# A change to a kernel

A Trainium2 kernel in raw Bass. Each change is traced through the code before it is run; then its result is given, and at the end why.

## The inputs

From the reference program:

~~~python
D_MODEL = 1024
BATCH = 1
SEQ = 256
DEPTH = 2
N_MIXERS = 4
D_FF = 2816
NORM_EPS = 1e-6
ROPE_THETA = 500000.0
ROPE_FRACTION = 4
BLOCK = 128
NEG_INF = -1e30
SWA_HEADS = 16
SWA_KV_HEADS = 2
SWA_HEAD_DIM = 64
SWA_WINDOW = 128
GDN_HEADS = 8
GDN_HEAD_DIM = 128
GDN_CONV = 4
GDN_CHUNK = 64
SSD_D_INNER = 2 * D_MODEL
SSD_HEAD_DIM = 64
SSD_HEADS = SSD_D_INNER // SSD_HEAD_DIM
SSD_GROUPS = 4
SSD_STATE = 128
SSD_CONV = 4
SSD_CHUNK = 128
DIL_PATTERN = ((128, 1), (512, 4), (2048, 16))
DIL_HEADS = 16
DIL_KV_HEADS = 4
DIL_HEAD_DIM = 64
kernel_name = "hybrid_interleaved_swa_gdn_ssd_dilated"
~~~

The reference program's inputs, by name, type and shape:

~~~text
x: float32 [1, 256, 1024]
positions: int32 [1, 256]
l0_norms: float32 [6, 1024]
l0_ffn_w_in: float32 [2, 1024, 5632]
l0_ffn_w_out: float32 [2, 2816, 1024]
a_w_in: float32 [1024, 1280]
a_b_in: float32 [1280]
a_sinks: float32 [16]
a_w_out: float32 [1024, 1024]
l1_norms: float32 [6, 1024]
l1_ffn_w_in: float32 [2, 1024, 5632]
l1_ffn_w_out: float32 [2, 2816, 1024]
b_w_in: float32 [1024, 4112]
b_conv_w: float32 [4, 3072]
b_A_log: float32 [8]
b_dt_bias: float32 [8]
b_norm: float32 [128]
b_w_out: float32 [1024, 1024]
l2_norms: float32 [6, 1024]
l2_ffn_w_in: float32 [2, 1024, 5632]
l2_ffn_w_out: float32 [2, 2816, 1024]
c_w_in: float32 [1024, 5152]
c_conv_w: float32 [4, 3072]
c_conv_b: float32 [3072]
c_dt_bias: float32 [32]
c_A_log: float32 [32]
c_D: float32 [32]
c_norm: float32 [2048]
c_w_out: float32 [2048, 1024]
l3_norms: float32 [6, 1024]
l3_ffn_w_in: float32 [2, 1024, 5632]
l3_ffn_w_out: float32 [2, 2816, 1024]
d_w_in: float32 [1024, 4608]
d_w_out: float32 [1024, 1024]
~~~

## The kernel

This version passes the check below. Parts that the changes do not touch are left out, as marked.

~~~python
from contextlib import ExitStack
import numpy as np
import concourse.bass as bass
from concourse import mybir
F32 = mybir.dt.float32
F32R = mybir.dt.float32r
I32 = mybir.dt.int32
ALU = mybir.AluOpType
ACT = mybir.ActivationFunctionType
AX = mybir.AxisListType
P = 128
D = 1024
KT = D // P
TT = 2
S = TT * P
DFF = 2816
EPS = 1e-6
FC = 256
STEPS = DFF // FC
SLOTS = 3
UNIT = 2048
NH, KVH, DH = 16, 2, 64
GQ = NH // KVH
QC, QKVC = NH * DH, (NH + 2 * KVH) * DH
ROT = DH // 4
HALF = ROT // 2
NEG = -1e30
GH, GD = 8, 128
HG = 4
NG = GH // HG
TAPS = 4
CT = 3 * GH
LEVELS = 7
STAGES = ["ffn", "swa", "ffn", "ffn", "gdn", "ffn"]
UNITS = {"ffn": 3 * STEPS, "swa": 9, "gdn": 21}
INPUTS = {"ffn": 1, "swa": 2, "gdn": 2}
UBASE = [sum(UNITS[s] for s in STAGES[:n]) for n in range(len(STAGES) + 1)]
TBASE = [sum(INPUTS[s] for s in STAGES[:n]) for n in range(len(STAGES) + 1)]
TOTAL = UBASE[-1]
FFN_OF = {n: i for i, n in enumerate(n for n, s in enumerate(STAGES) if s == "ffn")}
COEF = [0.5, 1.0, 0.5, 0.5, 1.0, 0.5]
CHUNKS = {1: (1024, "k"), 2: (1536, "k"), 3: (0, "q"), 4: (512, "q"), 5: (2048, "v"), 6: (2560, "v"),
          7: (3072, "z"), 8: (3584, "z")}
PROJ_UNITS = 17
TWO_PI = 2 * np.pi
PI_BELOW = 3.1415925
def build(nc, x, positions, l0_norms, l0_ffn_w_in, l0_ffn_w_out, a_w_in, a_b_in, a_sinks, a_w_out,
# ... lines 48 to 51 left out
    with ExitStack() as ctx:
        def sb(name, shape, dt=F32):
            return ctx.enter_context(nc.sbuf_tensor(name, shape, dt))
        def sem(name):
            return ctx.enter_context(nc.semaphore(name))
# ... lines 57 to 64 left out
        xg = sb("x_gained", [P, TT, D])
# ... lines 66 to 79 left out
        sink = sb("sinks", [P, NH])
        nsink = sb("minus_sinks", [P, NH])
        nm = sb("minus_rowmax", [P, TT, NH])
        rl = sb("row_sums", [P, TT, NH])
        es = sb("exp_sink", [P, TT, NH])
# ... lines 85 to 91 left out
        small = sb("gdn_small", [P, 20, TT, GH])
        PS = ctx.enter_context(nc.psum_tensor("banks", [P, 8, 512], F32))
        def view(at, *shape):
            n = int(np.prod(shape))
            v = arena[:, at:at + n]
            if len(shape) == 2:
                v = v.rearrange("p (a b) -> p a b", a=shape[0])
            if len(shape) == 3:
                v = v.rearrange("p (a b c) -> p a b c", a=shape[0], b=shape[1])
            return v
# ... lines 102 to 106 left out
        kT = view(3072, KVH, S)
        qT = view(3584, NH // 2, S)
        sc = view(5632, 2, 384)
# ... lines 110 to 112 left out
        smask = view(9600, 384)
# ... lines 114 to 128 left out
        NM = view(15360, 2, 512)
# ... lines 130 to 134 left out
        ov = [khat[:, 0, :], vb[:, 0, :]]
# ... lines 136 to 145 left out
        w_hi, w_lo, w_used = sem("w_hi"), sem("w_lo"), sem("w_used")
        ident_built, tables = sem("ident_built"), sem("tables_built")
        xg_ready, xT_ps, xT_hi, xT_lo = sem("xg_ready"), sem("xT_psum"), sem("xT_hi"), sem("xT_lo")
# ... lines 149 to 155 left out
        trig, dve_trig, cw_ps, cw_done = sem("trig"), sem("angles"), sem("conv_w_psum"), sem("conv_w")
        sp_ready, qkv_ready, rope_ready = sem("swa_proj"), sem("qkv_ready"), sem("rope_ready")
        sT_ps, sT_done = sem("qkT_psum"), sem("qkT_done")
        s_ready, s_masked, p_ready = sem("scores_ready"), sem("scores_masked"), sem("probs_ready")
        pT_ps, pT_done, pv_done = sem("probsT_psum"), sem("probsT_done"), sem("pv_done")
        snk_in, es_done, den_done = sem("sink_arg"), sem("exp_sink_done"), sem("den_done")
# ... lines 162 to 180 left out
        osq, oss_done, ro_done = sem("o_squared"), sem("o_sumsq"), sem("o_scale")
        def own(eng, s):
            n = [0]
            def link(ins, wait=True):
                n[0] += 1
                ins.then_inc(s, 1)
                if wait:
                    eng.wait_ge(s, n[0])
                return n[0]
            return link
        def tile_done(eng, t, first, n, used):
            if t == 0:
                eng.wait_ge(first, n)
            else:
                eng.wait_ge(w_used, used)
        def bc(ap, n):
            return ap.unsqueeze(2).to_broadcast([P, ap.shape[1], n])
        def rows(ap, n):
            return ap.unsqueeze(1).to_broadcast([P, n, ap.shape[1]])
        def heads(ap, n=HG):
            return ap.rearrange("p (h d) -> p h d", h=n)
        block = ctx.enter_context(nc.Block())
        @block.sync
        def _(sp):
            def slot(u, c, halves):
                if not (isinstance(u, int) and u < SLOTS):
                    sp.wait_ge(w_lo, u - SLOTS + 1)
                for dst, src in halves(raw[:, c % SLOTS, :]):
                    sp.dma_start(dst, src).then_inc(raw_in[c % SLOTS], 16)
            def up(w, j, k0):
                v = w.rearrange("(k p) (s n) -> p k s n", p=P, s=2)
                at = bass.ds(j * FC, FC)
                return lambda r: [(r.rearrange("p (k s n) -> p k s n", k=4, s=2)[:, :, s, :], v[:, k0:k0 + 4, s, at])
                                  for s in range(2)]
            def down(w, r0):
                return lambda r: [(r[:, k * D:(k + 1) * D], w[bass.ds(r0 + k * P, P), :]) for k in range(2)]
            def block(w, k0, nk, c0, nc_):
                v = w.rearrange("(k p) n -> p k n", p=P)
                h = nk // 2
                return lambda r: [(r[:, q * h * nc_:(q + 1) * h * nc_].rearrange("p (k n) -> p k n", k=h),
                                   v[:, k0 + q * h:k0 + (q + 1) * h, c0:c0 + nc_]) for q in range(2)]
            def ffn(base, wi, wo):
                slot(base, 0, up(wi, 0, 0))
                slot(base + 1, 1, up(wi, 0, 4))
                with sp.Fori(1, STEPS) as j:
                    slot(base + j * 3 - 1, 2, up(wi, j, 0))
                    slot(base + j * 3, 0, up(wi, j, 4))
                    slot(base + j * 3 + 1, 1, down(wo, j * FC - FC))
                slot(base + 3 * STEPS - 1, 2, down(wo, (STEPS - 1) * FC))
# ... lines 230 to 252 left out
        def _(pool):
            link = own(pool, pool_own)
            def gain_load(g):
                src = (l0_norms if g < 6 else l1_norms)[g % 6]
                pool.dma_start(gain[:, g % 2, :], src.partition_broadcast(P)).then_inc(gain_in[g % 2], 16)
            def select(v, op, fill, base, pattern, mult):
                link(pool.affine_select(out=v, in_=v, compare_op=op, fill=fill, base=base, pattern=pattern,
                                        channel_multiplier=mult))
# ... lines 261 to 287 left out
            def power(out, src, scale, shift, n, final=None):
                v = pwv[:, 0:n]
                link(pool.tensor_scalar(v, src, scale, shift, ALU.mult, ALU.add))
                ins = pool.tensor_tensor(out if final is None else v, v, mhalf[:, 0:n], ALU.pow)
                if final is not None:
                    link(ins)
                    ins = pool.tensor_scalar(out, v, final, None, ALU.mult)
                return ins
            def rope_group(t, c0, nh):
                v = qkv[:, t, c0:c0 + nh * DH].rearrange("p (h d) -> p h d", h=nh)
                x1, x2 = v[:, :, 0:HALF], v[:, :, HALF:ROT]
                tm = [rope[:, i, 0:nh * HALF].rearrange("p (h d) -> p h d", h=nh) for i in range(4)]
                c, s = rows(cs[:, t, :], nh), rows(sn[:, t, :], nh)
                pool.tensor_tensor(tm[0], x1, c, ALU.mult)
                pool.tensor_tensor(tm[1], x2, s, ALU.mult)
                pool.tensor_tensor(tm[2], x2, c, ALU.mult)
                link(pool.tensor_tensor(tm[3], x1, s, ALU.mult))
                pool.tensor_tensor(x1, tm[0], tm[1], ALU.subtract)
                return pool.tensor_tensor(x2, tm[2], tm[3], ALU.add)
            def swa():
                pool.wait_ge(trig, 1)
                for g, (c0, nh) in enumerate([(QC, KVH), (0, GQ), (512, GQ)]):
                    for t in range(TT):
                        pool.wait_ge(qkv_ready, 2 * g + t + 1)
                        ins = rope_group(t, c0, nh)
                        if g == 0:
                            link(ins)
                            src = qkv[:, t, QC:QC + P].rearrange("p (k d) -> p k d", k=KVH)
                            for dup in range(2):
                                dst = kdup[:, t, :].rearrange("p (k u d) -> p k u d", k=KVH, u=2)[:, :, dup, :]
                                ins = pool.tensor_copy(dst, src)
                                if dup == 0:
                                    link(ins)
                        ins.then_inc(rope_ready, 1)
                        pool.wait_ge(rope_ready, 2 * g + t + 1)
                pool.wait_ge(s_masked, 2 * NH)
                pool.tensor_tensor(es[:, :, :], nm[:, :, :], rows(sink[:], TT), ALU.add).then_inc(snk_in, 1)
                pool.wait_ge(es_done, 1)
                pool.tensor_tensor(rl[:, :, :], rl[:, :, :], es[:, :, :], ALU.add).then_inc(den_done, 1)
            sm = [small[:, i, :, :] for i in range(20)]
            def fl(i):
                return small[:, i, :, :].rearrange("p t h -> p (t h)")
            def gdn():
# ... lines 331 to 333 left out
                link(pool.tensor_scalar(sm[2], a_, 0.0, -2.0, ALU.max, ALU.mult))
                pool.tensor_tensor(sm[2], a_, sm[2], ALU.add).then_inc(gate_arg, 1)
                pool.wait_ge(gate_exp, 3)
                link(pool.tensor_scalar(sm[4], sm[4], 1.0, None, ALU.add))
                pool.tensor_scalar(sm[5], sm[3], 1.0, None, ALU.add).then_inc(gate_u, 1)
                pool.wait_ge(gate_u, 1)
                link(pool.tensor_scalar(sm[6], sm[5], -1.0, None, ALU.add))
# ... lines 341 to 347 left out
                def decays():
                    pool.wait_ge(gc_done, 2)
                    pool.tensor_tensor(sm[10], sm[10], sm[9], ALU.subtract).then_inc(gdl, 1)
                    pool.wait_ge(gdl, 1)
                    pool.tensor_scalar(sm[13], sm[9], -1.0, None, ALU.mult).then_inc(gdl, 1)
# ... lines 353 to 402 left out
            def base_of_next(n, kind):
                if kind == "gdn":
                    pool.wait_ge(c3["r1"], NG)
                pool.wait_ge(gain_in[0], 16 * (n + 2))
                pool.wait_ge(gain_in[1], 16 * (n + 1))
                pool.tensor_tensor(gpair[kind], gain[:, 0, :], gain[:, 1, :], ALU.mult).then_inc(base_ready, 1)
                pool.wait_ge(xT_ps, 4 * TBASE[n + 1])
                for t in range(TT):
                    pool.tensor_tensor(xg[:, t, :], xs[:, t, :], gain[:, 0, :], ALU.mult).then_inc(base_ready, 1)
# ... lines 412 to 440 left out
        def _(act):
# ... lines 442 to 445 left out
            act.dma_start(bias, a_b_in.partition_broadcast(P)).then_inc(const_in, 16)
            act.dma_start(sink[:], a_sinks.partition_broadcast(P)).then_inc(const_in, 16)
            act.dma_start(alog[:], b_A_log.partition_broadcast(P)).then_inc(const_in, 16)
            act.dma_start(dtb[:], b_dt_bias.partition_broadcast(P)).then_inc(const_in, 16)
            act.dma_start(nrm[:], b_norm.partition_broadcast(P)).then_inc(const_in, 16)
            act.dma_start(cwr[0:TAPS * CT, :], b_conv_w.rearrange("t (c p) -> (t c) p", p=P)).then_inc(const_in, 16)
            def hi(u, c, n=UNIT):
                if isinstance(u, int) and u >= total:
                    return
                third = (u - c % 3) // 3 if isinstance(u, int) else None
                act.wait_ge(raw_in[c % 3], 32 * (third + 1))
                if u >= SLOTS:
                    act.wait_ge(w_used, u - SLOTS + 1)
                act.activation(whi[:, c % 3, 0:n], raw[:, c % 3, 0:n], ACT.Copy).then_inc(w_hi, 1)
            def hi_loop(base, j, c):
                act.wait_ge(raw_in[c % 3], j * 32 + 32 * (base // 3 + c // 3 + 1))
                act.wait_ge(w_used, j * 3 + (base + c - SLOTS + 1))
                act.activation(whi[:, c % 3, :], raw[:, c % 3, :], ACT.Copy).then_inc(w_hi, 1)
            def turned(ti, m):
                t, h = divmod(m, 2)
                act.wait_ge(xT_ps, 4 * ti + m + 1)
                act.activation(xh[:, 4 * h:4 * h + 4, t * P:(t + 1) * P], heads(PS[:, 6 + h, :]),
                               ACT.Copy).then_inc(xT_hi, 1)
            def square_y(n, t):
                tile_done(act, t, y_ready, n + 1, UBASE[n + 1])
                act.wait_ge(xsq, TT * n + t + 1)
                act.activation(junk[:, t, :].rearrange("p (a b) -> p a b", a=2), PS[:, 2 * t:2 * t + 2, :],
                               ACT.Square, accum_out=yss[:, t:t + 1]).then_inc(ysq, 1)
            def enter(n):
                ti = TBASE[n]
                if n:
# ... lines 477 to 482 left out
                    act.activation(junk[:, 0, :].rearrange("p (a b) -> p a b", a=2), PS[:, 0:2, :], ACT.Copy,
                                   scale=yrs[:, 0:1]).then_inc(ys_done, 1)
                else:
                    hi(0, 0)
# ... lines 487 to 501 left out
                def silu(j):
                    for t in range(TT):
                        if t == 0:
                            act.wait_ge(h_ready, j + (STEPS * f + 1))
                        elif isinstance(j, int):
                            act.wait_ge(w_used, base + (3 * j + 1 if j else 2))
                        else:
                            act.wait_ge(w_used, j * 3 + (base + 1))
                        act.activation(sg[:, t, :], PS[:, 4 + t, 0:FC], ACT.Silu,
                                       scale=rstd[:, t:t + 1]).then_inc(silu_done, 1)
                def turn(j, high=hTh[:, :, :]):
                    act.wait_ge(hT_ps, j + (STEPS * f + 1))
                    act.activation(high.rearrange("p k s -> p (k s)"), PS[:, 6, :], ACT.Copy).then_inc(hT_hi, 1)
# ... lines 515 to 535 left out
            def swa(n):
                base = UBASE[n]
                hi(base + 3, 3)
                hi(base + 4, 4)
                hi(base + 5, 5)
                hi(base + 6, 6)
                def turn(e):
                    act.wait_ge(sT_ps, e + 1)
                    if e == 0:
                        act.activation(kT.rearrange("p k s -> p (k s)"), PS[:, 6, :], ACT.Copy).then_inc(sT_done, 1)
                    else:
                        act.activation(qT[:, 2 * e - 2:2 * e, :].rearrange("p k s -> p (k s)"),
                                       PS[:, 6 + e % 2, :], ACT.Copy).then_inc(sT_done, 1)
                turn(0)
                hi(base + 7, 7)
                turn(1)
                turn(2)
                for h in range(NH):
                    if h == 2:
                        turn(3)
                        turn(4)
                    act.wait_ge(s_masked, 2 * h + 2)
                    if h >= 3:
                        act.wait_ge(pT_ps, h - 2)
                    act.activation(pr[:, h % 3, 0:P], sc[:, h % 2, 0:P], ACT.Exp, scale=-1.0,
                                   bias=nm[:, 0, h:h + 1], accum_out=rl[:, 0, h:h + 1])
                    act.activation(pr[:, h % 3, P:384], sc[:, h % 2, P:384], ACT.Exp, scale=-1.0,
                                   bias=nm[:, 1, h:h + 1], accum_out=rl[:, 1, h:h + 1]).then_inc(p_ready, 1)
                act.wait_ge(snk_in, 1)
                act.activation(es[:, :, :], es[:, :, :], ACT.Exp).then_inc(es_done, 1)
                for m in range(4):
                    turned(TBASE[n] + 1, m)
                for c in range(8, 10):
                    hi(base + c, c)
            def gdn(n):
                base = UBASE[n]
                def f(i):
                    return small[:, i, :, :]
                hi(base + 3, 3)
                act.wait_ge(rstd_ready, n + 1)
                for s in range(1, PROJ_UNITS):
                    c = s // 2
                    if s % 2 == 0 and c <= 6:
                        for t in range(TT):
# ... lines 580 to 582 left out
                            act.activation(stage[:, t, :], PS[:, (0 if c % 2 else 2) + t, :], ACT.Copy,
                                           scale=rstd[:, t:t + 1]).then_inc(ch_evac, 1)
                    elif s % 2 == 0:
                        for t in range(TT):
# ... lines 587 to 661 left out
                for t in range(TT):
                    act.wait_ge(c3["o0"] if t == 0 else c3["o1"], NG)
                    act.activation(kbTv[:, t, :], ov[t], ACT.Square).then_inc(osq, 1)
                for m in range(4):
                    turned(TBASE[n] + 1, m)
# ... lines 667 to 674 left out
        def _(pe):
            def mm3(dst, sh, sl, wh, wl, start, stop):
                pe.matmul(dst, sh, wh, start=start, stop=False)
                pe.matmul(dst, sh, wl, start=False, stop=False)
                return pe.matmul(dst, sl, wh, start=False, stop=stop)
            def turn_x(ti, m):
                t, h = divmod(m, 2)
                pe.wait_ge(xg_ready, 4 * ti + m + 1)
                if m >= 2:
                    pe.wait_ge(xT_lo, 4 * ti + m - 1)
                for k in range(4):
                    last = pe.transpose(PS[:, 6 + h, k * P:(k + 1) * P],
                                        xg[:, t, (4 * h + k) * P:(4 * h + k + 1) * P], ident[:])
                last.then_inc(xT_ps, 1)
            def wide(c, t, bank, ncol, nk, k0, start, stop, ks=None):
                wh = whi[:, c % 3, 0:nk * ncol].rearrange("p (k n) -> p k n", k=nk)
                wl = wlo[:, c % 3, 0:nk * ncol].rearrange("p (k n) -> p k n", k=nk)
                for k in ks or range(nk):
                    tok = slice(t * P, (t + 1) * P)
                    last = mm3(bank, xh[:, k0 + k, tok], xl[:, k0 + k, tok], wh[:, k, :], wl[:, k, :],
                               start and k == 0, stop and k == nk - 1)
                return last
            def down(c, t, sh, sl, start, stop, ks=(0, 1)):
                for k in ks:
                    tok = slice(t * P, (t + 1) * P)
                    for h in range(2):
                        cols = slice(k * D + h * 512, k * D + h * 512 + 512)
                        pe.matmul(PS[:, 2 * t + h, :], sh[:, k, tok], whi[:, c % 3, cols],
                                  start=start and k == 0, stop=False)
                        pe.matmul(PS[:, 2 * t + h, :], sh[:, k, tok], wlo[:, c % 3, cols], start=False, stop=False)
                    for h in range(2):
                        cols = slice(k * D + h * 512, k * D + h * 512 + 512)
                        last = pe.matmul(PS[:, 2 * t + h, :], sl[:, k, tok], whi[:, c % 3, cols],
                                         start=False, stop=stop and k == 1)
                return last
            def begin(n):
                ti = TBASE[n]
                if n == 0:
                    turn_x(ti, 0)
                turn_x(ti, 1)
                pe.wait_ge(w_lo, UBASE[n] + 1)
                pe.wait_ge(xT_lo, 4 * ti + 1)
            def turn_next(n):
                if n + 1 < len(stages):
                    turn_x(TBASE[n + 1], 0)
            def ffn(n):
                f, base, ti = FFN_OF[n], UBASE[n], TBASE[n]
                def up(c, t, k0):
                    return wide(c, t, PS[:, 4 + t, :], 512, 4, k0, k0 == 0, k0 == 4)
                def turn(j):
                    pe.wait_ge(g_done, j * 2 + (2 * STEPS * f + 2))
                    for k in range(2):
                        for t in range(TT):
                            last = pe.transpose(PS[:, 6, k * S + t * P:k * S + (t + 1) * P],
                                                gated[:, t, k * P:(k + 1) * P], ident[:])
                    last.then_inc(hT_ps, 1)
                def up_step(j):
                    pe.wait_ge(w_lo, j * 3 + base)
                    for t in range(TT):
                        pe.wait_ge(g_done, j * 2 + (2 * STEPS * f + t - 1))
                        last = up(2, t, 0)
                    last.then_inc(w_used, 1)
                    turn(j - 1)
                    pe.wait_ge(w_lo, j * 3 + (base + 1))
                    up(0, 0, 4).then_inc(h_ready, 1)
                    up(0, 1, 4).then_inc(w_used, 1)
                def step(j, first):
                    up_step(j)
                    pe.wait_ge(w_lo, j * 3 + (base + 2))
                    pe.wait_ge(hT_lo, j + STEPS * f)
                    for t in range(TT):
                        last = down(1, t, hTh, hTl, first, False)
                    last.then_inc(w_used, 1)
                def first_tile():
                    up(0, 0, 0)
                    pe.wait_ge(w_lo, base + 2)
                    pe.wait_ge(xT_lo, 4 * ti + 2)
                    wide(1, 0, PS[:, 4, :], 512, 4, 4, False, False, (0, 1))
                    turn_x(ti, 2)
                    wide(1, 0, PS[:, 4, :], 512, 4, 4, False, True, (2, 3)).then_inc(h_ready, 1)
                    turn_x(ti, 3)
# ... lines 756 to 759 left out
                pe.wait_ge(xT_lo, 4 * ti + 4)
                up(1, 1, 4).then_inc(w_used, 1)
                step(1, True)
                with pe.Fori(2, STEPS - 1) as j:
# ... lines 764 to 772 left out
                pe.wait_ge(hT_lo, STEPS * f + j + 1)
                down(2, 0, lasth, lastl, False, True).then_inc(y_ready, 1)
                down(1, 1, hTh, hTl, False, False).then_inc(w_used, 1)
                down(2, 1, lasth, lastl, False, True, (0,))
                turn_next(n)
                down(2, 1, lasth, lastl, False, True, (1,)).then_inc(w_used, 1)
            def out_proj(n, c0):
                base, ti = UBASE[n], TBASE[n] + 1
                def part(i, t, ks=(0, 1)):
                    pe.wait_ge(xT_lo, 4 * ti + 2 * t + (1 if i < 2 else 2))
                    return down(c0 + i, t, xh[:, 2 * i:2 * i + 2, :], xl[:, 2 * i:2 * i + 2, :], i == 0, i == 3,
                                ks)
                pe.wait_ge(xg_ready, 4 * ti + 4)
                turn_x(ti, 0)
                turn_x(ti, 1)
                for i in range(2):
                    pe.wait_ge(w_lo, base + c0 + i + 1)
                    part(i, 0)
                    if i == 0:
                        turn_x(ti, 2)
                        turn_x(ti, 3)
                    part(i, 1).then_inc(w_used, 1)
                pe.wait_ge(w_lo, base + c0 + 3)
                part(2, 0)
                pe.wait_ge(w_lo, base + c0 + 4)
                part(3, 0).then_inc(y_ready, 1)
                part(2, 1).then_inc(w_used, 1)
                part(3, 1, (0,))
                turn_next(n)
                part(3, 1, (1,)).then_inc(w_used, 1)
            def swa(n):
                base, ti = UBASE[n], TBASE[n]
                vcol = QC + P
                def turn_q(e):
                    for i in range(2):
                        for t in range(TT):
                            pair = 2 * e - 2 + i
                            last = pe.transpose(PS[:, 6 + e % 2, i * S + t * P:i * S + (t + 1) * P],
                                                qkv[:, t, pair * P:(pair + 1) * P], ident[:])
                    last.then_inc(sT_ps, 1)
                kvbank = [PS[:, 4 + t, 0:2 * P] for t in range(TT)]
                begin(n)
                wide(0, 0, kvbank[0], 2 * P, KT, 0, True, False, range(4))
                pe.wait_ge(xT_lo, 4 * ti + 2)
                wide(0, 0, kvbank[0], 2 * P, KT, 0, False, True, range(4, KT)).then_inc(sp_ready, 1)
                pe.wait_ge(w_lo, base + 2)
                pe.wait_ge(ys_done, n)
# ... lines 820 to 822 left out
                turn_x(ti, 3)
                pe.wait_ge(xT_lo, 4 * ti + 3)
                wide(0, 1, kvbank[1], 2 * P, KT, 0, True, False, range(4))
                pe.wait_ge(xT_lo, 4 * ti + 4)
                wide(0, 1, kvbank[1], 2 * P, KT, 0, False, True, range(4, KT)).then_inc(w_used, 1)
                wide(1, 1, PS[:, 1, :], 512, 4, 0, True, False).then_inc(w_used, 1)
                for c in range(2, 5):
                    chunk, h = divmod(c - 1, 2)
# ... lines 831 to 833 left out
                    last = wide(c, 0, PS[:, 2 * chunk, :], 512, 4, 4 * h, h == 0, h == 1)
                    if h:
                        last.then_inc(sp_ready, 1)
                    wide(c, 1, PS[:, 2 * chunk + 1, :], 512, 4, 4 * h, h == 0, h == 1).then_inc(w_used, 1)
                    if c == 3:
                        pe.wait_ge(rope_ready, 2)
                        for kv in range(KVH):
                            for t in range(TT):
# ... lines 842 to 844 left out
                        pe.wait_ge(const_in, 16 * 7)
                        pe.transpose(PS[:, 7, 0:TAPS * CT], cwr[0:TAPS * CT, :],
                                     ident[0:TAPS * CT, 0:TAPS * CT]).then_inc(cw_ps, 1)
                pe.wait_ge(rope_ready, 4)
                pe.wait_ge(cw_done, 1)
                turn_q(1)
                pe.wait_ge(sT_done, 1)
                turn_q(2)
                for step in range(NH + 3):
                    if step == 2:
                        pe.wait_ge(rope_ready, 6)
                        pe.wait_ge(sT_done, 2)
                        turn_q(3)
                        pe.wait_ge(sT_done, 3)
                        turn_q(4)
                    h = step
                    if h < NH:
                        pair, po, kv = h // 2, (h % 2) * DH, h // GQ
                        pe.wait_ge(sT_done, 3 if h < GQ else 5)
                        if h < 2:
                            pe.wait_ge(qkv_ready, 6)
                        else:
                            pe.wait_ge(s_masked, 2 * (h - 1))
                        q, k = qT[po:po + DH, pair, :], kT[po:po + DH, kv, :]
                        pe.matmul(PS[:, h % 2, 0:P], q[:, 0:P], k[:, 0:P], start=True, stop=True)
                        pe.matmul(PS[:, h % 2, P:384], q[:, P:S], k, start=True, stop=True).then_inc(s_ready, 1)
                    g = step - 2
                    if 0 <= g < NH:
                        pe.wait_ge(p_ready, g + 1)
                        if g >= 2:
                            pe.wait_ge(pT_done, g - 1)
# ... lines 876 to 880 left out
                    if g >= 0:
                        pe.wait_ge(pT_done, g + 1)
                        if g == 0:
                            pe.wait_ge(sT_done, 5)
                        kv = g // GQ
                        v = slice(vcol + kv * DH, vcol + (kv + 1) * DH)
                        at = slice((g % GQ) * DH, (g % GQ + 1) * DH)
                        pe.matmul(PS[:, 4 + kv, at], pT[:, g % 2, 0:P], qkv[:, 0, v], start=True, stop=True)
                        pe.matmul(PS[:, 6 + kv, at], pT[:, g % 2, P:2 * P], qkv[:, 0, v], start=True, stop=False)
                        pe.matmul(PS[:, 6 + kv, at], pT[:, g % 2, 2 * P:384], qkv[:, 1, v],
                                  start=False, stop=True).then_inc(pv_done, 1)
                out_proj(n, 5)
            def gdn(n):
                base, ti = UBASE[n], TBASE[n]
                g_flat = small[:, 8, :, :].rearrange("p t h -> p (t h)")
                def col(i):
                    return slice(i * P, (i + 1) * P)
                def four(bank, lhs, rhs, start=True):
                    for i in range(HG):
                        last = pe.matmul(PS[:, bank, col(i)], lhs(i), rhs(i), start=start, stop=True)
                    return last
                def turn_chunk(c):
                    pe.wait_ge(ch_evac, 2 * c)
                    if c > 1:
                        pe.wait_ge(conv_done, 4 * (c - 1))
                    for i in range(4):
                        for t in range(TT):
                            at = (i % 2) * S + t * P
                            last = pe.transpose(PS[:, 6 + i // 2, at:at + P], stage[:, t, col(i)], ident[:])
                        if i % 2:
                            last.then_inc(fT_ready, 1)
# ... lines 912 to 1074 left out
        def _(dve):
            link = own(dve, dve_own)
            def lo(u, c):
                if isinstance(u, int) and u >= total:
                    return
                dve.wait_ge(w_hi, u + 1)
                dve.tensor_tensor(wlo[:, c % 3, :], raw[:, c % 3, :], whi[:, c % 3, :], ALU.subtract).then_inc(w_lo, 1)
            def turned(ti, m):
                t, h = divmod(m, 2)
                dve.wait_ge(xT_hi, 4 * ti + m + 1)
                at = (slice(None), slice(4 * h, 4 * h + 4), slice(t * P, (t + 1) * P))
                dve.tensor_tensor(xl[at], heads(PS[:, 6 + h, :]), xh[at], ALU.subtract).then_inc(xT_lo, 1)
            def scaled(n, t, g, out, h):
                dve.wait_ge(yrs_ready, TT * n + t + 1)
                return link(dve.scalar_tensor_tensor(out=out, in0=PS[:, 2 * t + h, :], scalar=yrs[:, t:t + 1],
                                                     in1=g[:, h * 512:h * 512 + 512], op0=ALU.mult, op1=ALU.mult),
                            wait=False)
# ... lines 1092 to 1120 left out
            def next_input(n, t):
                dve.wait_ge(base_ready, 3 * (n + 1))
                if t:
                    dve.wait_ge(xg_ready, 4 * TBASE[n + 1] + 2)
                made = [scaled(n, t, gpair[stages[n]], tmp[:, h, :], h) for h in range(2)]
                for h in range(2):
                    cols = slice(h * 512, h * 512 + 512)
                    dve.wait_ge(dve_own, made[h])
                    dve.tensor_tensor(xg[:, t, cols], tmp[:, h, :], xg[:, t, cols], ALU.add).then_inc(xg_ready, 1)
# ... lines 1130 to 1169 left out
                def mul(j):
                    for t in range(TT):
                        dve.wait_ge(silu_done, j * 2 + (2 * STEPS * f + t + 1))
                        dve.scalar_tensor_tensor(out=gated[:, t, :], in0=PS[:, 4 + t, FC:2 * FC],
                                                 scalar=rstd[:, t:t + 1], in1=sg[:, t, :],
                                                 op0=ALU.mult, op1=ALU.mult).then_inc(g_done, 1)
                def turn(j, high=hTh[:, :, :], low=hTl[:, :, :]):
                    dve.wait_ge(hT_hi, j + (STEPS * f + 1))
                    flat = "p k s -> p (k s)"
                    dve.tensor_tensor(low.rearrange(flat), PS[:, 6, :], high.rearrange(flat),
                                      ALU.subtract).then_inc(hT_lo, 1)
# ... lines 1181 to 1197 left out
            def swa(n):
                base = UBASE[n]
                scale = -DH ** -0.5
                def rows_out(g, bank, c0, nc_, used):
                    for t in range(TT):
                        tile_done(dve, t, sp_ready, g + 1, used)
                        dve.scalar_tensor_tensor(out=qkv[:, t, c0:c0 + nc_], in0=PS[:, bank(t), 0:nc_],
                                                 scalar=rstd[:, t:t + 1], in1=bias[:, c0:c0 + nc_],
                                                 op0=ALU.mult, op1=ALU.add).then_inc(qkv_ready, 1)
                dve.wait_ge(rstd_ready, n + 1)
                rows_out(0, lambda t: 4 + t, QC, QKVC - QC, base + 1)
                lo(base + 3, 3)
                lo(base + 4, 4)
                rows_out(1, lambda t: t, 0, 512, base + 3)
                lo(base + 5, 5)
                lo(base + 6, 6)
                dve.wait_ge(cw_ps, 1)
                dve.tensor_copy(cw[:], PS[:, 7, 0:TAPS * CT]).then_inc(cw_done, 1)
                rows_out(2, lambda t: 2 + t, 512, 512, base + 5)
                lo(base + 7, 7)
                for step in range(NH + 2):
                    h = step
                    if h < NH:
                        dve.wait_ge(s_ready, h + 1)
                        if h >= 2:
                            dve.wait_ge(p_ready, h - 1)
                        for t, cols in enumerate((slice(0, P), slice(P, 384))):
                            dve.tensor_tensor_reduce(out=sc[:, h % 2, cols], in0=PS[:, h % 2, cols],
                                                     in1=smask[:, cols], scale=scale, scalar=nsink[:, h:h + 1],
                                                     op0=ALU.add, op1=ALU.min,
                                                     accum_out=nm[:, t, h:h + 1]).then_inc(s_masked, 1)
                    g = step - 2
                    if g >= 0:
                        dve.wait_ge(pT_ps, g + 1)
                        dve.tensor_copy(pT[:, g % 2, :], PS[:, 2 + g % 2, 0:384]).then_inc(pT_done, 1)
                dve.wait_ge(den_done, 1)
                link(dve.reciprocal(es[:, :, :], rl[:, :, :]))
                dve.wait_ge(pv_done, NH)
                for t in range(TT):
                    for h in range(2):
                        cols = slice(h * 512, h * 512 + 512)
                        dve.tensor_tensor(heads(xg[:, t, cols], GQ), heads(PS[:, 4 + 2 * t + h, :], GQ),
                                          bc(es[:, t, h * GQ:(h + 1) * GQ], DH), ALU.mult).then_inc(xg_ready, 1)
                for m in range(4):
                    turned(TBASE[n] + 1, m)
                for c in range(8, 10):
                    lo(base + c, c)
            def gdn(n):
                base = UBASE[n]
                def f(i):
                    return small[:, i, :, :]
                dve.wait_ge(rstd_ready, n + 1)
                dve.wait_ge(w_used, base + 2)
                dve.tensor_copy(baT, PS[0:2 * GH, 4, 0:S]).then_inc(ba_cols, 1)
                lo(base + 3, 3)
                for s in range(1, PROJ_UNITS):
# ... lines 1254 to 1361 left out
                    dve.tensor_reduce(small[:, 18, t, :], heads(kbTv[:, t, :], GH), AX.X, ALU.add
                                      ).then_inc(oss_done, 1)
                dve.wait_ge(zn_done, TT)
                for t in range(TT):
                    dve.wait_ge(ro_done, t + 1)
                    link(dve.tensor_tensor(heads(ov[t], GH), heads(ov[t], GH), bc(small[:, 19, t, :], GD), ALU.mult))
                    for h in range(2):
                        cols = slice(h * 512, h * 512 + 512)
                        dve.tensor_tensor(xg[:, t, cols], ov[t][:, cols], zs[:, t, cols], ALU.mult
                                          ).then_inc(xg_ready, 1)
                for m in range(4):
                    turned(TBASE[n] + 1, m)
# ... lines 1374 to 1388 left out
_INS = ["x", "positions", "l0_norms", "l0_ffn_w_in", "l0_ffn_w_out", "a_w_in", "a_b_in", "a_sinks", "a_w_out",
        "l1_norms", "l1_ffn_w_in", "l1_ffn_w_out", "b_w_in", "b_conv_w", "b_A_log", "b_dt_bias", "b_norm", "b_w_out"]
def kernel(**inputs):
# ... lines 1392 to 1397 left out
    for name in _INS:
        a = _np.ascontiguousarray(inputs[name])
        arrays[f"in_{name}"] = a
        args.append(nc.dram_tensor(f"in_{name}", a.shape, _mybir.dt.from_np(a.dtype), kind="ExternalInput").ap())
    o = nc.dram_tensor("out_0", (1, S, D), F32, kind="ExternalOutput").ap()
# ... lines 1403 to 1406 left out
~~~

## The check

Each version is built for the chip and then run in the instruction-level simulator with its race detector on. The run must end, and the outputs must be finite and agree with the reference within bounds. A version can fail by a data race, a semaphore race, a deadlock, NaN or inf, wrong values, a read of memory that it has not written, or a refusal by the build. The simulator fills memory that was never written with NaN and refuses most reads of bytes that still belong to an earlier tile. The race detector takes semaphore waits and drains, with what follows from them, as order. Queue order serves between TensorE's matmuls and transposes, except in the row-tile case below; on another engine it does not order a compute instruction's write after an earlier compute instruction's read, whatever the distance. It also counts as data races, when nothing orders them, two engines on one PSUM bank and 32-partition quadrant, reads included; two matmuls from different row tiles of one tiling mode into one bank and quadrant; and two Pool instructions in which different Q7 cores both read or both write the same 16 partitions, the cores being counted from each operand's start partition. A wait on an engine's compute instruction covers its earlier compute instructions. Most reads of SBUF or PSUM bytes last written under another tensor's name are refused, padding included.

## Change 1, to the kernel above

~~~diff
--- before.py
+++ after.py
@@ -36,7 +36,7 @@
 INPUTS = {"ffn": 1, "swa": 2, "gdn": 2}
 UBASE = [sum(UNITS[s] for s in STAGES[:n]) for n in range(len(STAGES) + 1)]
 TBASE = [sum(INPUTS[s] for s in STAGES[:n]) for n in range(len(STAGES) + 1)]
-TOTAL = UBASE[-1]
+OUT_INPUTS = [TBASE[n] + 1 for n, s in enumerate(STAGES) if s != "ffn"]
 FFN_OF = {n: i for i, n in enumerate(n for n, s in enumerate(STAGES) if s == "ffn")}
 COEF = [0.5, 1.0, 0.5, 0.5, 1.0, 0.5]
 CHUNKS = {1: (1024, "k"), 2: (1536, "k"), 3: (0, "q"), 4: (512, "q"), 5: (2048, "v"), 6: (2560, "v"),
@@ -193,6 +193,8 @@
                 eng.wait_ge(first, n)
             else:
                 eng.wait_ge(w_used, used)
+        def order(ti, m):
+            return (m % 2, m // 2) if ti in OUT_INPUTS else (m // 2, m % 2)
         def bc(ap, n):
             return ap.unsqueeze(2).to_broadcast([P, ap.shape[1], n])
         def rows(ap, n):
@@ -320,10 +322,13 @@
                                     link(ins)
                         ins.then_inc(rope_ready, 1)
                         pool.wait_ge(rope_ready, 2 * g + t + 1)
-                pool.wait_ge(s_masked, 2 * NH)
-                pool.tensor_tensor(es[:, :, :], nm[:, :, :], rows(sink[:], TT), ALU.add).then_inc(snk_in, 1)
-                pool.wait_ge(es_done, 1)
-                pool.tensor_tensor(rl[:, :, :], rl[:, :, :], es[:, :, :], ALU.add).then_inc(den_done, 1)
+                for kv in range(KVH):
+                    hs = slice(kv * GQ, (kv + 1) * GQ)
+                    pool.wait_ge(s_masked, 2 * GQ * (kv + 1))
+                    pool.tensor_tensor(es[:, :, hs], nm[:, :, hs], rows(sink[:, hs], TT), ALU.add
+                                       ).then_inc(snk_in, 1)
+                    pool.wait_ge(es_done, kv + 1)
+                    pool.tensor_tensor(rl[:, :, hs], rl[:, :, hs], es[:, :, hs], ALU.add).then_inc(den_done, 1)
             sm = [small[:, i, :, :] for i in range(20)]
             def fl(i):
                 return small[:, i, :, :].rearrange("p t h -> p (t h)")
@@ -462,7 +467,7 @@
                 act.wait_ge(w_used, j * 3 + (base + c - SLOTS + 1))
                 act.activation(whi[:, c % 3, :], raw[:, c % 3, :], ACT.Copy).then_inc(w_hi, 1)
             def turned(ti, m):
-                t, h = divmod(m, 2)
+                t, h = order(ti, m)
                 act.wait_ge(xT_ps, 4 * ti + m + 1)
                 act.activation(xh[:, 4 * h:4 * h + 4, t * P:(t + 1) * P], heads(PS[:, 6 + h, :]),
                                ACT.Copy).then_inc(xT_hi, 1)
@@ -546,11 +551,18 @@
                     else:
                         act.activation(qT[:, 2 * e - 2:2 * e, :].rearrange("p k s -> p (k s)"),
                                        PS[:, 6 + e % 2, :], ACT.Copy).then_inc(sT_done, 1)
+                def sink_exp(kv):
+                    act.wait_ge(snk_in, kv + 1)
+                    v = es[:, :, kv * GQ:(kv + 1) * GQ]
+                    act.activation(v, v, ACT.Exp).then_inc(es_done, 1)
                 turn(0)
-                hi(base + 7, 7)
                 turn(1)
                 turn(2)
                 for h in range(NH):
+                    if h == 4:
+                        hi(base + 7, 7)
+                    if h == GQ + 1:
+                        sink_exp(0)
                     if h == 2:
                         turn(3)
                         turn(4)
@@ -561,9 +573,9 @@
                                    bias=nm[:, 0, h:h + 1], accum_out=rl[:, 0, h:h + 1])
                     act.activation(pr[:, h % 3, P:384], sc[:, h % 2, P:384], ACT.Exp, scale=-1.0,
                                    bias=nm[:, 1, h:h + 1], accum_out=rl[:, 1, h:h + 1]).then_inc(p_ready, 1)
-                act.wait_ge(snk_in, 1)
-                act.activation(es[:, :, :], es[:, :, :], ACT.Exp).then_inc(es_done, 1)
-                for m in range(4):
+                turned(TBASE[n] + 1, 0)
+                sink_exp(1)
+                for m in range(1, 4):
                     turned(TBASE[n] + 1, m)
                 for c in range(8, 10):
                     hi(base + c, c)
@@ -678,10 +690,10 @@
                 pe.matmul(dst, sh, wl, start=False, stop=False)
                 return pe.matmul(dst, sl, wh, start=False, stop=stop)
             def turn_x(ti, m):
-                t, h = divmod(m, 2)
+                t, h = order(ti, m)
                 pe.wait_ge(xg_ready, 4 * ti + m + 1)
-                if m >= 2:
-                    pe.wait_ge(xT_lo, 4 * ti + m - 1)
+                if t:
+                    pe.wait_ge(xT_lo, 4 * ti + (m if ti in OUT_INPUTS else m - 1))
                 for k in range(4):
                     last = pe.transpose(PS[:, 6 + h, k * P:(k + 1) * P],
                                         xg[:, t, (4 * h + k) * P:(4 * h + k + 1) * P], ident[:])
@@ -776,22 +788,24 @@
                 down(2, 1, lasth, lastl, False, True, (0,))
                 turn_next(n)
                 down(2, 1, lasth, lastl, False, True, (1,)).then_inc(w_used, 1)
-            def out_proj(n, c0):
+            def out_proj(n, c0, turned=False):
                 base, ti = UBASE[n], TBASE[n] + 1
                 def part(i, t, ks=(0, 1)):
-                    pe.wait_ge(xT_lo, 4 * ti + 2 * t + (1 if i < 2 else 2))
+                    pe.wait_ge(xT_lo, 4 * ti + 2 * (i // 2) + t + 1)
                     return down(c0 + i, t, xh[:, 2 * i:2 * i + 2, :], xl[:, 2 * i:2 * i + 2, :], i == 0, i == 3,
                                 ks)
-                pe.wait_ge(xg_ready, 4 * ti + 4)
-                turn_x(ti, 0)
-                turn_x(ti, 1)
+                if not turned:
+                    turn_x(ti, 0)
+                    turn_x(ti, 1)
                 for i in range(2):
                     pe.wait_ge(w_lo, base + c0 + i + 1)
                     part(i, 0)
                     if i == 0:
+                        pe.wait_ge(xg_ready, 4 * ti + 4)
                         turn_x(ti, 2)
+                    part(i, 1).then_inc(w_used, 1)
+                    if i == 0:
                         turn_x(ti, 3)
-                    part(i, 1).then_inc(w_used, 1)
                 pe.wait_ge(w_lo, base + c0 + 3)
                 part(2, 0)
                 pe.wait_ge(w_lo, base + c0 + 4)
@@ -810,6 +824,14 @@
                             last = pe.transpose(PS[:, 6 + e % 2, i * S + t * P:i * S + (t + 1) * P],
                                                 qkv[:, t, pair * P:(pair + 1) * P], ident[:])
                     last.then_inc(sT_ps, 1)
+                def scores(h):
+                    pair, po, kv = h // 2, (h % 2) * DH, h // GQ
+                    pe.wait_ge(sT_done, 3 if h < GQ else 5)
+                    if h >= 2:
+                        pe.wait_ge(s_masked, 2 * (h - 1))
+                    q, k = qT[po:po + DH, pair, :], kT[po:po + DH, kv, :]
+                    pe.matmul(PS[:, h % 2, 0:P], q[:, 0:P], k[:, 0:P], start=True, stop=True)
+                    pe.matmul(PS[:, h % 2, P:384], q[:, P:S], k, start=True, stop=True).then_inc(s_ready, 1)
                 kvbank = [PS[:, 4 + t, 0:2 * P] for t in range(TT)]
                 begin(n)
                 wide(0, 0, kvbank[0], 2 * P, KT, 0, True, False, range(4))
@@ -834,6 +856,11 @@
                     last = wide(c, 0, PS[:, 2 * chunk, :], 512, 4, 4 * h, h == 0, h == 1)
                     if h:
                         last.then_inc(sp_ready, 1)
+                    if c == 4:
+                        pe.wait_ge(sT_done, 3)
+                        pe.wait_ge(qkv_ready, 4)
+                        scores(0)
+                        scores(1)
                     wide(c, 1, PS[:, 2 * chunk + 1, :], 512, 4, 4 * h, h == 0, h == 1).then_inc(w_used, 1)
                     if c == 3:
                         pe.wait_ge(rope_ready, 2)
@@ -845,29 +872,21 @@
                         pe.wait_ge(const_in, 16 * 7)
                         pe.transpose(PS[:, 7, 0:TAPS * CT], cwr[0:TAPS * CT, :],
                                      ident[0:TAPS * CT, 0:TAPS * CT]).then_inc(cw_ps, 1)
-                pe.wait_ge(rope_ready, 4)
-                pe.wait_ge(cw_done, 1)
-                turn_q(1)
-                pe.wait_ge(sT_done, 1)
-                turn_q(2)
-                for step in range(NH + 3):
+                        pe.wait_ge(rope_ready, 4)
+                        pe.wait_ge(cw_done, 1)
+                        turn_q(1)
+                        pe.wait_ge(sT_done, 1)
+                        turn_q(2)
+                for step in range(2, NH + 3):
                     if step == 2:
                         pe.wait_ge(rope_ready, 6)
                         pe.wait_ge(sT_done, 2)
                         turn_q(3)
                         pe.wait_ge(sT_done, 3)
                         turn_q(4)
-                    h = step
-                    if h < NH:
-                        pair, po, kv = h // 2, (h % 2) * DH, h // GQ
-                        pe.wait_ge(sT_done, 3 if h < GQ else 5)
-                        if h < 2:
-                            pe.wait_ge(qkv_ready, 6)
-                        else:
-                            pe.wait_ge(s_masked, 2 * (h - 1))
-                        q, k = qT[po:po + DH, pair, :], kT[po:po + DH, kv, :]
-                        pe.matmul(PS[:, h % 2, 0:P], q[:, 0:P], k[:, 0:P], start=True, stop=True)
-                        pe.matmul(PS[:, h % 2, P:384], q[:, P:S], k, start=True, stop=True).then_inc(s_ready, 1)
+                        pe.wait_ge(qkv_ready, 6)
+                    if step < NH:
+                        scores(step)
                     g = step - 2
                     if 0 <= g < NH:
                         pe.wait_ge(p_ready, g + 1)
@@ -889,7 +908,12 @@
                         pe.matmul(PS[:, 6 + kv, at], pT[:, g % 2, P:2 * P], qkv[:, 0, v], start=True, stop=False)
                         pe.matmul(PS[:, 6 + kv, at], pT[:, g % 2, 2 * P:384], qkv[:, 1, v],
                                   start=False, stop=True).then_inc(pv_done, 1)
-                out_proj(n, 5)
+                    if step == NH - 1:
+                        pe.wait_ge(xg_ready, 4 * ti + 6)
+                        turn_x(ti + 1, 0)
+                    if step == NH:
+                        turn_x(ti + 1, 1)
+                out_proj(n, 5, True)
             def gdn(n):
                 base, ti = UBASE[n], TBASE[n]
                 g_flat = small[:, 8, :, :].rearrange("p t h -> p (t h)")
@@ -1080,7 +1104,7 @@
                 dve.wait_ge(w_hi, u + 1)
                 dve.tensor_tensor(wlo[:, c % 3, :], raw[:, c % 3, :], whi[:, c % 3, :], ALU.subtract).then_inc(w_lo, 1)
             def turned(ti, m):
-                t, h = divmod(m, 2)
+                t, h = order(ti, m)
                 dve.wait_ge(xT_hi, 4 * ti + m + 1)
                 at = (slice(None), slice(4 * h, 4 * h + 4), slice(t * P, (t + 1) * P))
                 dve.tensor_tensor(xl[at], heads(PS[:, 6 + h, :]), xh[at], ALU.subtract).then_inc(xT_lo, 1)
@@ -1198,8 +1222,26 @@
             def swa(n):
                 base = UBASE[n]
                 scale = -DH ** -0.5
-                def rows_out(g, bank, c0, nc_, used):
+                def masked(h):
+                    dve.wait_ge(s_ready, h + 1)
+                    if h >= 2:
+                        dve.wait_ge(p_ready, h - 1)
+                    for t, cols in enumerate((slice(0, P), slice(P, 384))):
+                        dve.tensor_tensor_reduce(out=sc[:, h % 2, cols], in0=PS[:, h % 2, cols],
+                                                 in1=smask[:, cols], scale=scale, scalar=nsink[:, h:h + 1],
+                                                 op0=ALU.add, op1=ALU.min,
+                                                 accum_out=nm[:, t, h:h + 1]).then_inc(s_masked, 1)
+                def normed(kv):
+                    hs = slice(kv * GQ, (kv + 1) * GQ)
+                    dve.wait_ge(den_done, kv + 1)
+                    link(dve.reciprocal(es[:, :, hs], rl[:, :, hs]))
+                    dve.wait_ge(pv_done, GQ * (kv + 1))
                     for t in range(TT):
+                        dve.tensor_tensor(heads(xg[:, t, kv * 512:kv * 512 + 512], GQ),
+                                          heads(PS[:, 4 + 2 * t + kv, :], GQ), bc(es[:, t, hs], DH), ALU.mult
+                                          ).then_inc(xg_ready, 1)
+                def rows_out(g, bank, c0, nc_, used, tiles=range(TT)):
+                    for t in tiles:
                         tile_done(dve, t, sp_ready, g + 1, used)
                         dve.scalar_tensor_tensor(out=qkv[:, t, c0:c0 + nc_], in0=PS[:, bank(t), 0:nc_],
                                                  scalar=rstd[:, t:t + 1], in1=bias[:, c0:c0 + nc_],
@@ -1213,33 +1255,26 @@
                 lo(base + 6, 6)
                 dve.wait_ge(cw_ps, 1)
                 dve.tensor_copy(cw[:], PS[:, 7, 0:TAPS * CT]).then_inc(cw_done, 1)
-                rows_out(2, lambda t: 2 + t, 512, 512, base + 5)
-                lo(base + 7, 7)
-                for step in range(NH + 2):
-                    h = step
-                    if h < NH:
-                        dve.wait_ge(s_ready, h + 1)
-                        if h >= 2:
-                            dve.wait_ge(p_ready, h - 1)
-                        for t, cols in enumerate((slice(0, P), slice(P, 384))):
-                            dve.tensor_tensor_reduce(out=sc[:, h % 2, cols], in0=PS[:, h % 2, cols],
-                                                     in1=smask[:, cols], scale=scale, scalar=nsink[:, h:h + 1],
-                                                     op0=ALU.add, op1=ALU.min,
-                                                     accum_out=nm[:, t, h:h + 1]).then_inc(s_masked, 1)
+                rows_out(2, lambda t: 2 + t, 512, 512, base + 5, (0,))
+                masked(0)
+                masked(1)
+                rows_out(2, lambda t: 2 + t, 512, 512, base + 5, (1,))
+                for step in range(2, NH + 2):
+                    if step == 6:
+                        lo(base + 7, 7)
+                    if step < NH:
+                        masked(step)
                     g = step - 2
                     if g >= 0:
                         dve.wait_ge(pT_ps, g + 1)
                         dve.tensor_copy(pT[:, g % 2, :], PS[:, 2 + g % 2, 0:384]).then_inc(pT_done, 1)
-                dve.wait_ge(den_done, 1)
-                link(dve.reciprocal(es[:, :, :], rl[:, :, :]))
-                dve.wait_ge(pv_done, NH)
-                for t in range(TT):
-                    for h in range(2):
-                        cols = slice(h * 512, h * 512 + 512)
-                        dve.tensor_tensor(heads(xg[:, t, cols], GQ), heads(PS[:, 4 + 2 * t + h, :], GQ),
-                                          bc(es[:, t, h * GQ:(h + 1) * GQ], DH), ALU.mult).then_inc(xg_ready, 1)
-                for m in range(4):
-                    turned(TBASE[n] + 1, m)
+                    if step == GQ + 4:
+                        normed(0)
+                turned(TBASE[n] + 1, 0)
+                turned(TBASE[n] + 1, 1)
+                normed(1)
+                turned(TBASE[n] + 1, 2)
+                turned(TBASE[n] + 1, 3)
                 for c in range(8, 10):
                     lo(base + c, c)
             def gdn(n):
@@ -1362,11 +1397,12 @@
                     dve.tensor_reduce(small[:, 18, t, :], heads(kbTv[:, t, :], GH), AX.X, ALU.add
                                       ).then_inc(oss_done, 1)
                 dve.wait_ge(zn_done, TT)
-                for t in range(TT):
-                    dve.wait_ge(ro_done, t + 1)
-                    link(dve.tensor_tensor(heads(ov[t], GH), heads(ov[t], GH), bc(small[:, 19, t, :], GD), ALU.mult))
-                    for h in range(2):
-                        cols = slice(h * 512, h * 512 + 512)
+                for hg in range(NG):
+                    hs, cols = slice(hg * HG, hg * HG + HG), slice(hg * 512, hg * 512 + 512)
+                    for t in range(TT):
+                        dve.wait_ge(ro_done, t + 1)
+                        link(dve.tensor_tensor(heads(ov[t][:, cols]), heads(ov[t][:, cols]),
+                                               bc(small[:, 19, t, hs], GD), ALU.mult))
                         dve.tensor_tensor(xg[:, t, cols], ov[t][:, cols], zs[:, t, cols], ALU.mult
                                           ).then_inc(xg_ready, 1)
                 for m in range(4):
~~~

### Trace

**Step 1. Hunks in order.**
- `TOTAL` goes and `OUT_INPUTS` is added. The stages give TBASE 0, 1, 3, 4, 5, 7, 8, so `OUT_INPUTS` is [2, 6].
- `order(ti, m)` returns (t, h): half-major for ti 2 and 6, the old order elsewhere.
- Pool `swa`: the sink work is split by kv over `es`, `nm`, `rl`, `snk_in`, `es_done`, `den_done`.
- Scalar: `turned` uses `order`; `sink_exp`; `hi(base + 7, 7)` moves to h == 4; `turned(.., 0)` comes before `sink_exp(1)`.
- TensorE: `turn_x` waits are changed; `out_proj` gets a flag; `scores(0)` and `scores(1)` move inside c == 4; `turn_q(1)` and `turn_q(2)` move to c == 3; `turn_x(ti + 1, 0)` and `turn_x(ti + 1, 1)` move into the step loop.
- Vector: `masked`, `normed`, `rows_out` by tile, `lo(base + 7, 7)` at step 6, and the gdn output loop half-major.

**Step 2. Early scores: are banks 0 and 1 free?** c = 1, 2 give chunk 0, banks 0 and 1; c = 3, 4 give banks 2 and 3. `scores(0)` and `scores(1)` write banks 0 and 1 after `pe.wait_ge(qkv_ready, 4)`. `rows_out(0)` gives counts 1 and 2, and `rows_out(1)`, which reads banks 0 and 1, gives 3 and 4. The wait covers those reads. Bank 0 always has po = 0 and bank 1 always po = 64, so no two row tiles of the scores share a bank.

**Step 3. Early `turn_q`.** `turn_q(1)` uses bank 7 after `cw_done` 1. The Vector copy of `cw` follows `lo(base + 6, 6)`, which needs `hi(base + 6, 6)` and `w_used` at base + 4. c = 3 supplies that before its tail waits. `rope_ready` 4 needs `qkv_ready` 4, reached after c = 2. `turn_q(2)` uses bank 6 after `sT_done` 1. Scalar's `turn(1)` and `turn(2)` no longer sit behind `hi(base + 7, 7)`, which would have needed c = 4's `w_used`. The chain moves.

**Step 4. Interleave at c == 4.** The Vector queue runs tile 0 of `rows_out(2)` (`sp_ready` 3), `masked(0)`, `masked(1)`, then tile 1 (`w_used` base + 5). TensorE gives `sp_ready` 3, both scores, then `wide(c, 1, ..)` with that increment. The orders agree. Banks 2 and 3 are next written by the probability transposes, after `qkv_ready` 6 at step 2.

**Step 5. Unit 7.** Scalar issues `hi(base + 7, 7)` before h = 4 and Vector's `lo` comes at step 6. `w_used` base + 5 is already met, and h ≤ 3 needs only `s_masked` 8, `pT_ps` 1 and, for `turn(3)` and `turn(4)` at h == 2, `sT_ps` 4 and 5. No cycle appears here.

**Step 6. First half of the normalisation.** Pool waits for `s_masked` 16; Scalar's `sink_exp(0)` comes before h = 9, after the exps of heads 0–7. `es_done` 1 therefore orders `rl` for those heads before Pool's add. Vector's `normed(0)` at step 12 needs `pv_done` 8. `pT_ps` 11, passed just before it, comes from TensorE's step 12, beyond head 7's product at step 10. It completes, reading banks 4 and 6 while TensorE writes 5 and 7. `xg_ready` reaches 4·ti + 6.

**Step 7. `turn_x(ti + 1, 0)` at step 15.** Here ti = 1 and the output input is 2. `pe.wait_ge(xg_ready, 4 * ti + 6)` covers both reads of `normed(0)`, so bank 6 may be overwritten. t = 0, so there is no `xT_lo` wait. TensorE goes on to step 16.

**Step 8. Can `turn_x(ti + 1, 1)` at step 16 finish?** `order(2, 1)` is (t, h) = (1, 0): bank 6 again. The line `if t: pe.wait_ge(xT_lo, 4 * ti + (m if ti in OUT_INPUTS else m - 1))` waits for `xT_lo` ≥ 4·2 + 1 = 9. Inputs 0 and 1 have brought it to 8. The ninth increment is Vector's `turned(TBASE[n] + 1, 0)`.

That call follows the loop `for step in range(2, NH + 2)`, whose last trip is step 17. There g = 15 and Vector executes `dve.wait_ge(pT_ps, g + 1)`, that is 16.

On TensorE, g = step − 2 in the block beginning `if 0 <= g < NH:` with `pe.wait_ge(p_ready, g + 1)`. The transposes themselves lie in lines left out, but the printed block allows one head a step: head 14 at step 16 and head 15 at step 17. `pT_ps` is thus 15 while TensorE stands at the end of step 16.

**Step 9. Could another path break the cycle?** Scalar can finish h = 15 (`pT_ps` 13 is enough, and `masked(15)` ran at Vector step 15), then take `turned(2, 0)` after `xT_ps` 9 and raise `xT_hi`. It cannot raise `xT_lo`. The Trainium skill describes the Vector queue as strict FIFO, so `turned` cannot pass the blocked wait at step 17. TensorE's reordering pulls weight loads ahead only; matmuls stay in program order, and the head 15 transposes sit behind the wait in the same stream. Hence TensorE waits for `xT_lo` 9 and Vector for `pT_ps` 16, each owed by the other.

**Step 10. Remaining places.** `part(i, t)` waits for 2·(i // 2) + t + 1, matching the half-major order. In gdn `turned` is false; Vector writes all four `xg` pieces and then turns them with nothing of TensorE's between, so `turn_x(ti, 1)` is met there. `turn_x(ti, 2)` takes bank 7 after `xg_ready` 4·ti + 4. The gdn slices are [P, 4, 128] against `bc` of 4 heads: legal. `TOTAL` has no printed use.

**Step 11. Weighing.** Nothing earlier in the swa path shows an unordered access on the printed lines. The cycle in step 8 rests on fixed program order in two queues and on exact counts, so it occurs on every schedule, at the first swa stage. The forecast is that the run stops with TensorE and Vector waiting on each other.

Verdict before the run: it deadlocks (chance of passing: 3 in 100).

### Result

The version deadlocked.

~~~text
DeadlockException: Deadlock detected!
simulate(): machine quiescent with 25 timeline(s) still parked — deadlock:
  core 0 I-1141: parked on SemWait { wait: SyncWait { sync_type: semaphore, id: 116, ant_name: Some("xT_psum"), wait_mode: sem_ge_imm, wait_value: Some(10), wait_reg: None }, receive_overhead_ns: 8 }
  core 0 I-2641: parked on SemWait { wait: SyncWait { sync_type: semaphore, id: 118, ant_name: Some("xT_lo"), wait_mode: sem_ge_imm, wait_value: Some(9), wait_reg: None }, receive_overhead_ns: 29 }
  core 0 I-5521: parked on SemWait { wait: SyncWait { sync_type: semaphore, id: 148, ant_name: Some("probsT_psum"), wait_mode: sem_ge_imm, wait_value: Some(16), wait_reg: None }, receive_overhead_ns: 7 }
[cut]
~~~

## Trying a fix

Step 8 found it. `xT_lo` 9 is TensorE inside `turn_x(ti + 1, 1)` at step 16, `probsT_psum` 16 Vector at step 17, and `xT_psum` 10 Scalar in `turned(2, 1)`. The call must follow head 15's transposes, so it moves one step later.

~~~diff
--- before.py
+++ after.py
@@ -912,5 +912,5 @@
                         pe.wait_ge(xg_ready, 4 * ti + 6)
                         turn_x(ti + 1, 0)
-                    if step == NH:
+                    if step == NH + 1:
                         turn_x(ti + 1, 1)
                 out_proj(n, 5, True)
~~~

At the end of step 17 TensorE has issued head 15's transposes, so Vector leaves its loop and `turned(2, 0)` brings `xT_lo` to 9. Scalar then gets `xT_psum` 10, and the last product still follows for `normed(1)`, which needs `pv_done` 16. Bank 6 stays free of other writers. The remaining risk is a race hidden so far, likely in left-out arena views such as `pr`, now written before the last rotations finish. Chance of passing: 83 in 100.

The patched version passed the check.

The run confirms that the build and the simulator's check pass; the version was not run on a chip. The patch cures the fault and gives up one step of the second turn's overlap. "The call must follow head 15's transposes" is too strong: that holds only while Vector's `turned(TBASE[n] + 1, 0)` stays behind its loop. Calling that before step 17's `pT_ps` wait is another place to mend. The feared race on `pr`, a guess at left-out views, did not show.

## Why change 1 failed

A wait may stand only where the work that raises its count needs nothing that the waiting engine issues later. The rule comes from the code: exact counts and program order on each engine. Before the change, `out_proj` made both turns after the step loop, and both had t = 0, so neither waited for `xT_lo`. By the Trainium skill's page on hangs, an unsatisfiable set of semaphore waits hangs a kernel, so a chip would hang too (not run).

The trace in hindsight. The forecast was right. Steps 7 to 9 decided it: the count reached, the count owed, and no other path to the missing increment. Step 9 also foresaw that Scalar would pass the first `turned`, which agrees with its wait at the second.

The rate of one head's transposes a step in step 8 rests partly on left-out lines; the message and the passing run agree with it. The patched version settles that the early scores, the early `turn_q` calls, the split normalisation and the gdn order, which steps 2 to 6 and 10 closed, run without a fault in the simulator. The trace named no second fault.

To carry over. When an instruction that waits on another engine is moved earlier in its queue, find the line on that other engine which raises the count, and check that neither a wait before that line in its queue nor the line's own wait needs, directly or through a third engine, work that the first engine issues after its wait.
